# A change to a kernel

A Trainium2 kernel in raw Bass. Each change is traced through the code before it is run; then its result is given, and at the end why.

## The inputs

From the reference program:

~~~python
D_MODEL = 1024
BATCH = 1
SEQ = 256
DEPTH = 1
HEAD_DIM = 64
DILATED_GROUPS = ((128, 1), (512, 4), (2048, 16))
N_DIL = len(DILATED_GROUPS)
HEADS_PER_GROUP = 8
N_ATTN_HEADS = N_DIL * HEADS_PER_GROUP
ATTN_WIDTH = N_ATTN_HEADS * HEAD_DIM
ATTN_OUT_WIDTH = HEADS_PER_GROUP * HEAD_DIM
ATTN_BLOCK = 128
N_REL_BUCKETS = 32
REL_MAX_DISTANCE = 2048
D_INNER = 2 * D_MODEL
SSM_HEAD_DIM = 64
N_SSM_HEADS = D_INNER // SSM_HEAD_DIM
N_SSM_GROUPS = 4
HEADS_PER_SSM_GROUP = N_SSM_HEADS // N_SSM_GROUPS
D_STATE = 128
CONV_WIDTH = 4
SSD_CHUNK = 128
XBC_WIDTH = D_INNER + 2 * N_SSM_GROUPS * D_STATE
N_BRANCHES = 2
D_FF = -(-8 * D_MODEL // (3 * 256)) * 256
IN_PROJ_WIDTH = 3 * ATTN_WIDTH + D_INNER + XBC_WIDTH + N_SSM_HEADS + N_BRANCHES * D_MODEL
EPS = 1e-6
DEPTH_2 = 2
GRID_W = 64
CTX_LEN = 256
Q_BLOCK = 128
D_FF_2 = 2816
N_MOD = 9
ROPE_BASE = 10000.0
NEG = -1e30
A_HEADS = 8
A_KV_HEADS = 2
A_WINDOW = 128
B_HEADS = 4
B_V_DIM = 2 * HEAD_DIM
C_HEADS = 8
C_V = 64
def setup_inputs(seed=0):
    out = dict(first_inputs(seed))
    for name, value in second_inputs(seed + 1).items():
        if name != "x":
            out[name + "_2"] = value
    return out
def setup_inputs(seed=0):
    import zlib
    import numpy as np
    out = dict(_drawn_inputs(seed))
    spreads = {}
    factors = {'norm1_w': 3.155,
     'conv_b': 3.896,
     'ssm_norm_w': 5.359,
     'norm2_w': 4.305,
     'final_norm_w': 2.841,
     'a_q_norm_2': 8.0,
     'a_k_norm_2': 8.0,
     'a_sink_2': 8.0,
     'b_q_norm_2': 8.0,
     'b_k_norm_2': 8.0,
     'b_lambda_q1_2': 64.0,
     'b_lambda_k1_2': 64.0,
     'b_lambda_q2_2': 8.0,
     'b_lambda_k2_2': 8.0,
     'b_sub_norm_2': 6.444,
     'c_q_a_norm_2': 8.0,
     'c_kv_a_norm_2': 8.0,
     'c_w_uq_2': 3.077,
     'c_q_nope_norm_2': 8.0,
     'c_q_rope_norm_2': 8.0,
     'c_k_nope_norm_2': 8.0,
     'c_k_rope_norm_2': 8.0,
     'd_q_norm_2': 27.624,
     'd_k_norm_2': 30.631,
     'd_rpb_2': 41.036}
    for name, (base, spread) in spreads.items():
        noise = np.random.default_rng([zlib.crc32(name.encode()), seed]).standard_normal(out[name].shape)
        drawn = base * np.exp(spread * noise) if base else spread * noise
        out[name] = jnp.asarray(drawn.astype(out[name].dtype))
    for name, factor in factors.items():
        out[name] = (out[name] * factor).astype(out[name].dtype)
    return out
~~~

## The kernel

This version passes the check below. Parts that the changes do not touch are left out, as marked.

~~~python
from contextlib import ExitStack
import numpy as np
import concourse.bass as bass
from concourse import mybir
ALU = mybir.AluOpType
ACT = mybir.ActivationFunctionType
F32 = mybir.dt.float32
F32R = mybir.dt.float32r
AX = mybir.AxisListType
P = 128
S = 256
NT = S // P
D = 1024
KD = D // P
HD = 64
# ... lines 16 to 20 left out
HG = 8
# ... lines 22 to 25 left out
SH = DI // 64
# ... lines 27 to 29 left out
CONV = 4
XBC = DI + 2 * SG * 128
KX = XBC // P
FF = 2816
KF = FF // P
NMOD = 9
LAYERS = 2
CT = 8
# ... lines 38 to 41 left out
BANKS = 3
SIDE = 4
WT = 512
TW = 256
# ... lines 46 to 54 left out
GRID_W, WIN_COLS, WIN_ROWS = 64, 16, 8
# ... lines 56 to 58 left out
QR, KVR, ROPE = 768, 256, 32
# ... lines 60 to 92 left out
    col = np.arange(GRID_W)
# ... lines 94 to 120 left out
class Steps:
    def __init__(self, engine, sem):
        self.engine, self.sem, self.done = engine, sem, 0
    def __call__(self, instruction):
        instruction.then_inc(self.sem, 1)
        self.done += 1
        self.engine.wait_ge(self.sem, self.done)
# ... lines 128 to 130 left out
        mine = [(stage, i) for stage in stages for i in range(stage.n)]
        steps += [(a + (b - a) * (j + 0.5) / len(mine), n, j, *step) for j, step in enumerate(mine)]
    return [(stage, i) for _, _, _, stage, i in sorted(steps, key=lambda s: s[:3])]
def build(nc, W, consts, where, out):
    with ExitStack() as ctx:
# ... lines 136 to 172 left out
        psum = ctx.enter_context(nc.psum_tensor("psum", [P, 8, 512], F32))
# ... lines 174 to 178 left out
        def col(name, k=0, n=1):
            a = COLS[name][0] + k
            return cols[:, a:a + n]
# ... lines 182 to 189 left out
        evac_act, evac_dve = sem("banks_read_by_scalar"), sem("banks_read_by_vector")
        cols_in, ones_in, const_in, rel_in, ctx_in = (
            sem(n + "_landed") for n in ("columns", "ones", "constants", "rel_table", "context"))
# ... lines 193 to 241 left out
        bank_free = []
# ... lines 243 to 246 left out
        class Stream(Stage):
# ... lines 248 to 256 left out
            def bank(self, g):
                return (self.group + g) % BANKS
            def wait_bank(self, pe, g):
                if self.group + g >= BANKS:
                    pe.wait_ge(*bank_free[self.group + g - BANKS])
# ... lines 262 to 277 left out
        class LinearF(Stream):
            def __init__(self, weights, k_tiles, blocks, x, a, dest, func=ACT.Copy, scale=None, evacs=None,
                         evac=None, head=None, tail=None):
                self.place(weights)
                self.k_tiles, self.blocks, self.x, self.a = k_tiles, blocks, x, a
                self.w = a.stop - a.start
                self.dest, self.func, self.scale = dest, func, scale
                chunks = list(range(self.n))
                first, last = (chunks[:HALVED] if head else []), (chunks[-HALVED:] if tail else [])
                self.passes = [(c, half) for half in head or () for c in first]
                self.passes += [(c, None) for c in chunks[len(first):self.n - len(last)]]
                self.passes += [(c, half) for half in tail or () for c in last]
                self.second = [half for halves in (head, tail) if halves for half in halves[1:]]
                halved = [b for b in range(blocks) if last and b * k_tiles >= CT * last[0]]
                sums = [(b, None) for b in range(blocks - len(halved))] + [(b, half) for half in tail or () for b in halved]
                self.sum_at = {(b, half.start if half else None): g for g, (b, half) in enumerate(sums)}
                self.groups([evac] * len(sums) if evac else evacs or ["evac_act"] * blocks)
                self.n = len(self.passes)
                self.half0 = take("halves", len(first) + len(last))
                self.tail = tail or ()
# ... lines 298 to 323 left out
            def tensor(self, pe, i):
# ... lines 325 to 327 left out
                for q in range(CT * chunk, CT * (chunk + 1)):
# ... lines 329 to 336 left out
                    j, at0 = q % CT, self.a.start
# ... lines 338 to 344 left out
            def sums(self, b):
                return psum[:, self.bank(b), 0:self.w]
            def evac_scalar(self, act, step, i):
                for b in self.ended(i):
                    act.wait_ge(used, self.first + i + 1)
                    se.activation(self.dest[:, b, :], self.sums(b), self.func,
                                  scale=self.scale(b) if self.scale else 1.0).then_inc(evac_act, 1)
        class LinearT(Stream):
            def __init__(self, weights, k_tiles, width, x, tiles, dest, func=ACT.Copy, first_tile=0):
                self.place(weights)
                self.first_tile = first_tile
                self.k_tiles, self.width, self.x, self.tiles = k_tiles, width, x, tiles
                self.dest, self.func = dest, func
                self.each = self.size // width
                self.per = k_tiles // self.each
                self.groups(["evac_act"] * (len(tiles) * self.n // self.per))
            def tensor(self, pe, i):
                c, (b, part) = self.first + i, divmod(i, self.per)
                pe.wait_ge(lo_ready, c + 1)
                for n, t in enumerate(self.tiles):
# ... lines 365 to 367 left out
                    for j in range(self.each):
# ... lines 369 to 371 left out
                        last = self.product(psum[:, self.bank(g), 0:self.width], c,
                                            slice(j * self.width, (j + 1) * self.width), True,
                                            self.x[0][:, k, t * P:(t + 1) * P], self.x[1][:, k, t * P:(t + 1) * P],
                                            k == 0, k == self.k_tiles - 1)
                last.then_inc(used, 1)
            def evac_scalar(self, act, step, i):
                b, part = divmod(i, self.per)
                if part == self.per - 1:
                    act.wait_ge(used, self.first + i + 1)
                    for n, t in enumerate(self.tiles):
# ... lines 382 to 387 stand in the diff
                if i == 0:
                    keep_busy(pe, self.busy, SPARE_BANK)
                super().tensor(pe, i)
            def __init__(self, weights, k_tiles, x, a, gate, sums=True, tail=None):
                super().__init__(weights, k_tiles, KD, x, a, None, evac="evac_dve", tail=tail)
                self.gate, self.sums_squares = gate, sums
                self.read0 = counts["evac_dve"] - len(self.sum_at)
                if sums:
                    self.summed = [take("sums", 1) + 1 for _ in tail or (a,)]
            def evac_scalar(self, act, step, i): pass
            def evac_vector(self, dve, step, i):
                chunk, _, _, final = self.pass_of(i)
                at0 = self.a.start
                for k in self.ended(chunk):
# ... lines 402 to 408 left out
                    r, bank = resid[:, k, tokens], self.bank(g)
                    if self.gate is None:
                        last = ve.tensor_tensor(r, r, psum[:, bank, tokens.start - at0:tokens.stop - at0], ALU.add)
                    else:
                        layer, which = self.gate
                        for side in range(tokens.start // S, tokens.stop // S):
                            mine = slice(side * S, (side + 1) * S)
# ... lines 416 to 433 left out
        class Norm(Stage):
            def __init__(self, a, gain, shift, into=None, squares_at=None, summed=None, first_chunk=False,
                         busy=(0, 0)):
                self.busy = busy
                self.a, self.gain, self.shift, self.first_chunk = a, gain, shift, first_chunk
                self.in_place, self.squares_at = into is not None, squares_at
                self.sides = range(a.start // S, a.stop // S)
                n_sq = KD if squares_at is not None else 0
                self.sum0, self.vv0 = take("norm_sum", 1), take("norm_vv", 1 + KD)
                self.av0 = take("norm_av", n_sq + 1 + (0 if self.in_place else KD))
                self.rms0 = self.av0 + n_sq
                self.summed = take("sums", 1) + 1 if first_chunk else summed or counts["sums"]
                self.bank_read = counts["norms"]
                counts["norms"] = self.vv0 + 1
                self.normed0 = None if self.in_place else take("normed", KD)
                self.have = lambda k: []
# ... lines 450 to 468 left out
            def scalar(self, act, step, i):
                if self.squares_at is not None:
                    for k in range(KD):
                        for event in self.have(k):
                            act.wait_ge(*event)
# ... lines 474 to 480 left out
                se.activation(r, r, ACT.Exp, scale=-0.5).then_inc(norm_av, 1)
# ... lines 482 to 532 left out
        def modulated(layer, shift, scale, a, squares_at=None, summed=None, busy=(0, 0)):
# ... lines 534 to 536 left out
        class FfnUp(LinearF):
            def __init__(self, weights, tiles, a, pair, norms):
                super().__init__(weights, KD, 2 * tiles, normed, a, None, evacs=["evac_act", "evac_dve"] * tiles,
                                 head=[norm.a for norm in norms] if len(norms) > 1 else None)
                self.pair, self.norms = pair, norms
                self.hid0 = take("hidden", tiles)
# ... lines 543 to 551 left out
            def evac_scalar(self, act, step, i):
# ... lines 553 to 555 left out
                for b in self.ended(chunk):
                    raw, hi, _ = self.parts(b // 2)
                    if b % 2 == 0:
                        act.wait_ge(used, self.first + chunk + 1)
                        se.activation(raw, self.sums(b), ACT.Silu).then_inc(evac_act, 1)
                    else:
                        act.wait_ge(*bank_free[self.group + b])
                        se.copy(hi, raw).then_inc(hid_hi, 1)
            def evac_vector(self, dve, step, i):
# ... lines 565 to 567 left out
                for b in self.ended(chunk):
                    raw, hi, lo = self.parts(b // 2)
                    if b % 2 == 1:
                        dve.wait_ge(*bank_free[self.group + b - 1])
                        dve.wait_ge(used, self.first + chunk + 1)
                        ve.tensor_tensor(raw, raw, self.sums(b), ALU.mult).then_inc(evac_dve, 1)
                        dve.wait_ge(hid_hi, self.hid0 + b // 2 + 1)
                        ve.tensor_tensor(lo, raw, hi.bitcast(F32), ALU.subtract).then_inc(hid_ready, 1)
        def keep_busy(pe, times, bank=MOD_BANK):
# ... lines 577 to 582 left out
        TOK, CTX, ALL = slice(0, S), slice(S, 2 * S), slice(0, 2 * S)
# ... lines 584 to 617 left out
        class Setup(Stage):
            def sync(self, sp, i):
                for n, landed_half in enumerate(tokens_in):
                    mine = slice(n * KD // 2, (n + 1) * KD // 2)
                    sp.dma_start(resid[:, mine, TOK], W["x"][:, mine, :]).then_inc(landed_half, 16)
# ... lines 623 to 626 left out
                sp.dma_start(rowv[:], bass.AP(W["rowv"].tensor, 0, [[0, P], [1, N_ROWV]])).then_inc(const_in, 16)
            def scalar(self, act, step, i):
                act.dma_start(const[:, 0:2 * P], consts[:, 0:2 * P]).then_inc(ones_in, 16)
                act.dma_start(cols[:], W["cols"]).then_inc(cols_in, 16)
# ... lines 631 to 639 left out
        class FirstChunks(Stage):
            def sync(self, sp, i):
# ... lines 642 to 645 left out
                sp.dma_start(small[0:N_BUCKETS, 0:NG * HG], W["rel_bias"]).then_inc(rel_in, 16)
# ... lines 647 to 657 left out
        class Modulation(Stage):
            def __init__(self, rounds, ring):
                self.rounds, self.ring = rounds, ring
                self.n = rounds * (KD // 4 + 1) + 1
# ... lines 662 to 709 left out
            def vector(self, dve, step, i):
                r, k = self.at(i)
                nb = MOD_W // P
                if k < 0 and i > 0:
# ... lines 714 to 718 left out
                    ve.tensor_tensor(new, src, bias.to_broadcast([P, nb, 4, 2]), ALU.add).then_inc(mod_read, 1)
# ... lines 720 to 726 left out
            def __init__(self, vectors, after=()):
                self.after = after
                self.halves = [(layer, which, half) for layer, which in vectors for half in range(2)]
                self.round0 = take("half_rounds", len(self.halves))
                self.chunk0 = take("half_chunks", KD * len(self.halves))
                self.added = []
                for layer, which, _ in self.halves:
                    each = len(self.sides(layer, which))
                    self.added.append((take("half_adds", KD * each), each))
                self.n = (KD + 2) * len(self.halves)
# ... lines 737 to 857 left out
            def __init__(self):
                super().__init__(W["w_x"], KD, KX, normed, TOK, None, evacs=["evac_dve"] * KX)
# ... lines 860 to 883 left out
            def __init__(self, stage):
                self.stage = stage
# ... lines 886 to 893 left out
            def __init__(self):
                self.place(W["w_dt"])
                self.groups(["evac_act"])
# ... lines 897 to 909 left out
            def __init__(self, stage):
                self.stage = stage
# ... lines 912 to 1073 left out
        class Gating(Stage):
            n = 2 * SG + 1
            each = GW // P
            def __init__(self, z):
                self.z = z
# ... lines 1079 to 1089 left out
            def scalar(self, act, step, i):
# ... lines 1091 to 1100 left out
                if i == SG:
                    load_tables()
                    for half in range(2):
# ... lines 1104 to 1106 left out
                        se.activation(r, r, ACT.Exp, scale=-0.5).then_inc(gate_rstd, 1)
# ... lines 1108 to 1147 left out
            def __init__(self):
                self.stat = small[:, 128:128 + 12].rearrange("p (b n) -> p b n", b=3)
# ... lines 1150 to 1249 left out
        class BranchGate(LinearF):
            def __init__(self, weights, dest, nth):
                super().__init__(weights, KD, KD, normed, TOK, dest)
                self.nth = nth
            def evac_scalar(self, act, step, i):
                super().evac_scalar(act, step, i)
                if i == self.n - 1:
                    act.wait_ge(*bank_free[self.group + KD - 1])
                    se.activation(self.dest, self.dest, ACT.Sigmoid).then_inc(gate_done, 1)
        class SsmBranch(LinearF):
            def __init__(self):
                super().__init__(W["w_ssm_branch"], KI, KD, (ssm_hi, ssm_lo), TOK, None, evacs=["evac_dve"] * KD)
                self.ready = lambda k: (ssm_ready, k // Gating.each + 1)
# ... lines 1263 to 1269 left out
        class AttnBranch(LinearF):
            def __init__(self):
                super().__init__(W["w_attn_branch"], 4, KD, attn1, TOK, None, evacs=["evac_dve"] * KD)
                self.x = [t[:, 0:4, CTX] for t in normed]
                self.ready = lambda k: (a1_ready, 2)
# ... lines 1275 to 1278 left out
            def evac_vector(self, dve, step, i):
                dve.wait_ge(gate_done, 2)
                dve.wait_ge(used, self.first + i + 1)
                for b in self.ended(i):
# ... lines 1283 to 1285 left out
                    dve.wait_ge(*bank_free[self.group + b])
# ... lines 1287 to 1291 left out
        class LoadContext(Stage):
            def sync(self, sp, i):
                sp.wait_ge(merged_ready, KD)
                sp.wait_ge(mod_read, MOD_FIRST)
                sp.dma_start(resid[:, :, CTX], W["ctx"]).then_inc(ctx_in, 16)
        TT = 2 * NT
        TURN_BANK, SPARE_BANK = 7, 5
        def steps_of(*stages):
            return [(stage, i) for stage in stages for i in range(stage.n)]
        def beside(base, side, per=1):
            merged_steps, side = [], list(side)
            for j, step in enumerate(base):
                merged_steps.append(step)
                for _ in range(per):
                    if side and side[0][0] <= j:
                        merged_steps.append(side.pop(0)[1])
            return merged_steps + [step for _, step in side]
        hn_sq, hn_ms, hn_rstd, hn_done = (
            sem("heads_" + n) for n in ("squares_ready", "mean_ready", "rstd_ready", "normed"))
        class HeadItem:
            def __init__(self, x, heads, width, needs, to=None, gain=None, turn=None):
                self.x, self.heads, self.width, self.needs = x, heads, width, needs
                self.to, self.gain, self.turn = to if to is not None else x, gain, turn
        class HeadNorms(Stage):
            def __init__(self, items, space):
                self.items, self.n = items, len(items) + 2
                self.base = take("heads", len(items))
                self.space = space
                self.stat = small[:, 576:576 + 24].rearrange("p (b n) -> p b n", b=3)
            def done(self, j):
                return hn_done, self.base + j + 1
# ... lines 1323 to 1326 left out
            def scalar(self, act, step, i):
                if i < len(self.items):
                    it = self.items[i]
                    act.wait_ge(*it.needs)
# ... lines 1331 to 1333 left out
                if 1 <= i <= len(self.items):
# ... lines 1335 to 1337 left out
                    se.activation(stat, stat, ACT.Exp, scale=-0.5).then_inc(hn_rstd, 1)
# ... lines 1339 to 1372 left out
        class GainTables(Stage):
            def __init__(self, gains, cos, sin, width, tables):
                self.gains, self.cos, self.sin, self.width, self.tables = gains, cos, sin, width, tables
# ... lines 1376 to 1388 left out
        class TurnItem:
            def __init__(self, tiles, needs, out, scale=1.0, pair=False, busy=(0, SPARE_BANK)):
                self.busy = busy
                self.tiles, self.needs, self.out, self.scale, self.pair = tiles, needs, out, scale, pair
        class Turns(Stage):
            def __init__(self, items):
                self.items, self.n = items, len(items)
                self.base = take("turns", len(items))
                self.hi0 = take("turned_hi", sum(it.pair for it in items))
            def done(self, j):
                return tn_done, self.base + j + 1
            def psum(self, it):
                rows, n = it.tiles[0].shape[1], len(it.tiles) * P
                return psum[0:rows, TURN_BANK, 0:n]
            def tensor(self, pe, i):
                it = self.items[i]
                keep_busy(pe, *it.busy)
                for event in it.needs:
                    pe.wait_ge(*event)
# ... lines 1408 to 1412 left out
            def scalar(self, act, step, i):
# ... lines 1414 to 1419 left out
                se.activation(out, src, ACT.Copy, scale=it.scale).then_inc(tn_hi if it.pair else tn_done, 1)
            def vector(self, dve, step, i):
                it = self.items[i]
                if it.pair:
                    dve.wait_ge(tn_hi, self.hi0 + sum(a.pair for a in self.items[:i]) + 1)
                    hi, lo = it.out
                    src = self.psum(it)
                    if len(lo.shape) == 3:
                        src = src.rearrange("p (a n) -> p a n", a=lo.shape[1])
                    ve.scalar_tensor_tensor(out=lo, in0=src, scalar=it.scale, in1=hi.bitcast(F32),
                                            op0=ALU.mult, op1=ALU.subtract).then_inc(tn_done, 1)
        aa_scores, aa_max, aa_exp, aa_probs, aa_turned, aa_copied, aa_copied2, aa_pv, aa_out = (
# ... lines 1432 to 1439 stand in the diff
        class Attend(Stage):
            def __init__(self, units, s, turned, busy=(0, 0)):
                self.busy = busy
                self.units, self.n = units, len(units) + 3
                self.s, self.turned = s, turned
                self.base = take("pairs", len(units))
                self.stat = small[:, 128:128 + 16].rearrange("p (b n) -> p b n", b=4)
                self.joint0 = take("joint", 0)
                joint, single = take("joint", 0), take("single", 0)
                for u in units:
                    if u.lam is not None:
                        joint += 1
                    else:
                        single += 1
                    u.probs = (aa_probs, joint) if u.lam is not None else (aa_exp, self.base + units.index(u) + 1)
                    u.second = (aa_copied2, single)
                    u.read = (aa_max if u.bias is not None else aa_exp, self.base + units.index(u) + 1)
                counts["joint"], counts["single"] = joint, single
            def tensor(self, pe, i):
                if i < len(self.units):
                    u = self.units[i]
                    for event in u.needs:
                        pe.wait_ge(*event)
                    if i == 2:
                        keep_busy(pe, self.busy[0], SPARE_BANK)
                    if i >= 2:
                        pe.wait_ge(*self.units[i - 2].read)
                    for n, (q, stretches) in enumerate(u.maps):
                        at0 = 0
# ... lines 1469 to 1472 left out
                    if u.rows is not None:
                        turn, rows = u.rows
                        for n in range(2):
                            last = te.matmul(psum[:, 2 * (i % 2) + n, 0:rows[n].shape[1]], turn, rows[n],
                                             start=False, stop=True)
                    last.then_inc(aa_scores, 1)
                if 2 <= i < len(self.units) + 2:
                    j, u = i - 2, self.units[i - 2]
# ... lines 1481 to 1486 stand in the diff
                    for n in range(len(u.values)):
                        for k in range(len(u.values[n])):
                            last = te.transpose(psum[:, 4 + n, k * P:(k + 1) * P],
                                                self.s[:, j % 3, n, k * P:(k + 1) * P], ident)
                    last.then_inc(aa_turned, 1)
                if i >= 3:
                    j, u = i - 3, self.units[i - 3]
                    pe.wait_ge(aa_copied, self.base + j + 1)
                    pe.wait_ge(*u.second)
                    if j >= 1:
                        pe.wait_ge(aa_out, self.base + j)
                    at0 = 0
# ... lines 1499 to 1504 left out
            def scalar(self, act, step, i):
# ... lines 1506 to 1512 left out
                if i < len(self.units):
# ... lines 1514 to 1516 left out
                    for n in range(2):
                        s = self.s[:, i % 3, n, 0:w]
                        src, scale = (s, -1.0) if u.bias is not None else (psum[:, 2 * (i % 2) + n, 0:w], 1.0)
# ... lines 1520 to 1522 left out
            def vector(self, dve, step, i):
# ... lines 1524 to 1535 left out
                if i >= 3:
                    j, u = i - 3, self.units[i - 3]
                    dve.wait_ge(aa_pv, self.base + j + 1)
                    stat, sums = self.stat[:, j % 4, :], psum[:, 6, 0:P]
# ... lines 1540 to 1544 left out
                    last.then_inc(aa_out, 1)
# ... lines 1546 to 1564 left out
            def weights(self, dve, step, i):
# ... lines 1566 to 1573 left out
                ve.scalar_tensor_tensor(out=s[:, 0, 0:u.width], in0=s[:, 1, 0:u.width], scalar=stat[:, 3:4],
                                        in1=s[:, 0, 0:u.width], op0=ALU.mult, op1=ALU.add).then_inc(aa_probs, 1)
                step(ve.reciprocal(stat[:, 2:3], stat[:, 2:3]))
        BK, BV, AK, AV, BQ, AQ = 0, 512, 1024, 1152, 1280, 1792
        ab = at(0, TT, 2304)
        q2 = at(9216, 8, 512)
        k2 = at(13312, 5, 512)
        head_space = at(15872, 3, 512)
        s_ab = at(17408, 3, 2, 516)
        turned_ab = at(20504, 2, 2, 512)
        turn_tables = at(25088, 8, NT, HD)
        sub_sq = at(23576, 512)
        lam = small[:, 104:105]
        lam_tmp = small[:, 106:108]
        minus_sink = small[:, 108:116]
# ... lines 1589 to 1592 left out
        class Lambda(Stage):
# ... lines 1594 to 1597 left out
            def vector(self, dve, step, i):
# ... lines 1599 to 1602 left out
                ve.tensor_reduce(lam_tmp, lam_prod, AX.X, ALU.add).then_inc(lam_dots, 1)
                dve.wait_ge(lam_ready, 1)
                step(ve.tensor_tensor(lam, lam_tmp[:, 0:1], lam_tmp[:, 1:2], ALU.subtract))
                step(ve.tensor_scalar(lam, lam, -1.0, -(0.8 - 0.6), ALU.mult, ALU.add))
        no_mask = C("masks")[:, 3 * S:4 * S]
        def mask(n):
            start, step_to_zeros = where["masks"][0] + n * S, (3 - n) * S
# ... lines 1610 to 1632 stand in the diff
            n = 2
            def __init__(self, t, after):
                self.t, self.after = t, after
                self.base = take("sub", 1)
                self.y = ab[:, t, BQ:BQ + 512]
                self.r, self.fits, self.total, self.few = (
                    small[:, 600 + 16 * self.base + 4 * k:604 + 16 * self.base + 4 * k] for k in range(4))
            def scalar(self, act, step, i):
                if i == 0:
# ... lines 1642 to 1644 left out
                    se.activation(sub_sq, self.y, ACT.Square, scale=2.0 ** -20).then_inc(sub_squares, 1)
                else:
                    act.wait_ge(sub_ms, self.base + 1)
                    step(se.activation(self.r, self.r, ACT.Ln, scale=2.0 ** 40))
                    se.activation(self.r, self.r, ACT.Exp, scale=-0.5).then_inc(sub_rstd, 1)
            def vector(self, dve, step, i):
# ... lines 1651 to 1663 left out
                else:
# ... lines 1665 to 1668 left out
                    ve.tensor_tensor(y, y, r, ALU.mult).then_inc(sub_done, 1)
# ... lines 1670 to 1693 left out
        class SpreadKeys(Stage):
            def __init__(self, after):
                self.after = after
# ... lines 1697 to 1702 left out
        class GridLoad(Stage):
            n = NT * 4
            def __init__(self, after):
                self.after = after
                self.landed = take("bias", 16 * 32) + 16 * 32
            def sync(self, sp, i):
                if i == 0:
                    sp.wait_ge(*self.after)
                t, pair = divmod(i, 4)
# ... lines 1712 to 1717 left out
        def grid_pairs(t, needs):
            mine, units = slice(t * P, (t + 1) * P), []
            for j in range(4):
                units.append(Pair([(dq_t[a, j, mine], [dk_t[a, j, :]]) for a in (slice(0, HD), slice(HD, P))], mask(2),
                                  [[dv[:, kt, h * HD:(h + 1) * HD] for kt in range(TT)] for h in (2 * j, 2 * j + 1)],
                                  o_grid[:, t, j * P:(j + 1) * P].rearrange("p (n d) -> p n d", n=2),
                                  needs=needs if j == 0 else (),
                                  rows=(C("mirror64"), [grid_rows[:, h, t, :] for h in (2 * j, 2 * j + 1)])))
# ... lines 1726 to 1736 left out
        class Output(Stage):
            parts = ((0, 2), (2, 4), (4, 6), (6, 7), (7, 8))
            n = len(parts)
            def __init__(self, down):
                self.down = down
# ... lines 1742 to 1744 left out
            def tensor(self, pe, i):
                a, b = self.parts[i]
                pe.wait_ge(*bank_free[self.down.group + b - 1])
# ... lines 1748 to 1763 left out
        def ffn(up, down, tiles, a, pair, gate, norms, tail=None, sums=True):
# ... lines 1765 to 1769 left out
        norm1 = Norm(TOK, lambda k, s: col("norm1", k), None, squares_at=norm1_sq, first_chunk=True,
                     busy=(12, 10))
# ... lines 1772 to 1801 left out
        def in_order(*lists):
            segments.append([([Merged([step for steps in lists for step in steps])], 0, 1)])
        class Merged(Stage):
            def __init__(self, steps):
                self.steps, self.n = steps, len(steps)
# ... lines 1807 to 1814 left out
        def in_halves(down, layer, shift):
            return [modulated(layer, shift, shift + 1, half, summed=n)
                    for half, n in zip([half for c, half in down.passes if c == down.passes[-1][0]], down.summed)]
        def joined(down, norms, up_steps):
            steps = steps_of(down)
            return [*steps[:1 - HALVED], (norms[0], 0), *steps[1 - HALVED:], up_steps[0], (norms[1], 0), *up_steps[1:]]
        x_norm_first = modulated(0, 0, 1, TOK, squares_at=at(0, KD, S), busy=(0, 20))
        x_norm_first.have = lambda k: [(norm_vv, last_norm.vv0 + 2 + k)]
        up, down = ffn(W["w_gu10"], W["w_down10"], KF, ALL, hidden, (0, 2), [ctx_norm, x_norm_first], tail=(CTX, TOK))
        ctx_norm, x_norm = norms = in_halves(down, 0, 3)
# ... lines 1825 to 1836 stand in the diff
        cos_sin = lambda g, t: [tab[:, t, :] for tab in tables64[g]]
        def last_of(stage, group):
            return bank_free[stage.group + group]
        head_items = [HeadItem(heads_of(ab, t, BK, 8), 8, HD, last_of(c_k, t - 2), gain=row("bk")) for t in ctx_t]
        head_items += [HeadItem(heads_of(ab, t, AK, 2), 2, HD, last_of(c_a, t - 2), gain=row("ak")) for t in ctx_t]
        head_items += [HeadItem(heads_of(ab, t, BK, 8), 8, HD, last_of(x_k, t), turn=cos_sin("bk", t)) for t in x_t]
        head_items += [HeadItem(heads_of(ab, t, AK, 2), 2, HD, last_of(x_a, t), turn=cos_sin("ak", t)) for t in x_t]
        head_items += [HeadItem(heads_of(ab, t, BQ, 8), 8, HD, last_of(x_q, t), turn=cos_sin("bq", t)) for t in x_t]
# ... lines 1845 to 1899 stand in the diff
        norms2 = in_halves(ab_out, 0, 6)
        up2, down2 = ffn(W["w_gu20"], W["w_down20"], KF, ALL, hidden, (0, 8), norms2, tail=(CTX, TOK))
        norms1 = in_halves(down2, 1, 0)
        up1, down1 = ffn(W["w_gu11"], W["w_down11"], KF, ALL, hidden, (1, 2), norms1, tail=(TOK, CTX))
        x_norm, ctx_norm = cd_norms = in_halves(down1, 1, 3)
        tables = GainTables(("cqr", "ckr"), *rope32, ROPE, [tables32[g] for g in ("cqr", "ckr")])
        block1 = [*joined(ab_out, norms2, steps_of(up2)), *joined(down2, norms1, steps_of(up1)), *steps_of(tables)]
# ... lines 1907 to 1910 left out
        def projection(tiles, name, width, dest, first_tile=0):
# ... lines 1912 to 1931 left out
        head_items = [HeadItem(whole(cq, t, 0, QR), 1, QR, last_of(p_cq, t)) for t in x_t]
# ... lines 1933 to 1945 left out
        heads = HeadNorms(head_items, head_space_cd)
        spread = SpreadKeys(heads.done(9))
        turn_items = [TurnItem([cq[:, t, m * P:(m + 1) * P] for t in x_t], [heads.done(1)],
# ... lines 1949 to 1958 left out
        for tiles, dest, need in ((x_t, mk_x, 21), (ctx_t, mk_c, 23)):
            turn_items += [TurnItem([mk[:, t, (h + j) * MQ:(h + j + 1) * MQ] for j in range(2) for t in tiles],
                                    [heads.done(need), (kr_spread, 1)], dest[0:MQ, h:h + 2, :],
                                    busy=(10 if need == 21 and h == 0 else 0, 6)) for h in range(0, 8, 2)]
        first_needs = [bank_free[-1 - n] for n in range(BANKS)] + [(bias_in, grid_load.landed)]
        base = counts["turns"]
        units = grid_pairs(0, first_needs + [(tn_done, base + 14)]) + grid_pairs(1, [])
        units += mla_pairs(0, [(tn_done, base + 26)]) + mla_pairs(1, [])
        attend = Attend(units, s_cd, turned_cd)
# ... lines 1968 to 1970 left out
        turns = Turns(turn_items)
        u_q.ready = lambda k: turns.done(k)
        u_kv_x.ready = lambda k: turns.done(6 + k)
        h_steps, t_steps = steps_of(heads), steps_of(turns)
        head_places = (6, 7, 10, 11, 12, 13, 14, 15, 16, 17, 18, 19, 22, 23, 28, 29, 32, 33, 35, 36, 38, 39, 41, 42)
        turn_places = (14, 15, 16, 17, 18, 19, 20, 21, 25, 26, 31, 32, 38, 39, 41, 42, 43, 43)
        side = [*zip(head_places, h_steps), *zip(turn_places, t_steps), (30, (spread, 0))]
        side.sort(key=lambda placed: placed[0])
        base_steps = beside(steps_of(*cd_main), [(2 * n, step) for n, step in enumerate(steps_of(grid_load))])
        places = [n for n, (stage, _) in enumerate(base_steps) if stage is not grid_load]
        side = [(places[j], step) for j, step in side]
# ... lines 1982 to 1984 left out
        side = [(0, h_steps[24]), (1, h_steps[25])]
        side += [(2 + n // 2, t_steps[18 + n]) for n in range(8)]
        side += [(7, t_steps[26]), (11, t_steps[27]), (15, t_steps[28]), (18, t_steps[29])]
        in_order(beside(steps_of(attend), side, per=4))
# ... lines 1989 to 1992 left out
        up, down = ffn(W["w_gu21"], W["w_down21"], KF, TOK, hidden_x, (1, 8), [norm], sums=False)
        output = steps_of(Output(down))
        side = [((b * KF - 1) // CT + (2 if b < 7 else 1), step) for (_, b), step in zip(Output.parts, output)]
# ... lines 1996 to 2023 left out
def t_tiles(w, width, each=None):
# ... lines 2025 to 2041 left out
    c_q, c_dq, c_kv, c_kr, c_dk, c_dv = (cd[:, a:b] for a, b in zip([0, *cc[:-1]], cc))
    ab = x["ab_w_in_2"][0]
    aq = ab[:, :512].reshape(D, 2, 4, HD).transpose(0, 2, 1, 3).reshape(D, 512)
    ab = np.concatenate([aq, ab[:, 512:]], 1)
# ... lines 2046 to 2057 left out
        "w_abk": t_tiles(ab[:, 1280:], WT), "w_aba": t_tiles(ab[:, 1024:1280], TW),
        "w_abq": t_tiles(np.concatenate([ab[:, 512:1024], ab[:, :512]], 1), WT), "w_ab_out": f_tiles(x["ab_w_out_2"][0]),
# ... lines 2060 to 2094 left out
    W = {name: nc.dram_tensor("in_" + name, a.shape, F32, kind="ExternalInput").ap() for name, a in laid.items()}
# ... lines 2096 to 2099 left out
~~~

## The check

Each version is built for the chip and then run in the instruction-level simulator with its race detector on. The run must end, and the outputs must be finite and agree with the reference within bounds. A version can fail by a data race, a semaphore race, a deadlock, NaN or inf, wrong values, a read of memory that it has not written, or a refusal by the build. The simulator fills memory that was never written with NaN and refuses most reads of bytes that still belong to an earlier tile.

## Change 1, to the kernel above

~~~diff
--- before.py
+++ after.py
@@ -382,6 +382,16 @@
                         g = b * len(self.tiles) + n
                         se.activation(self.dest[:, t - self.first_tile, b * self.width:(b + 1) * self.width],
                                       psum[:, self.bank(g), 0:self.width], self.func).then_inc(evac_act, 1)
+        class LinearBeside(LinearT):
+            beside_banks = (5, 7)
+            second_bank_free = ()
+            def bank(self, g):
+                return self.beside_banks[g % 2]
+            def wait_bank(self, pe, g):
+                if g >= 2:
+                    pe.wait_ge(*bank_free[self.group + g - 2])
+                if g % 2 == 1:
+                    pe.wait_ge(*self.second_bank_free[g // 2])
         class IntoResid(LinearF):
             busy = 0
             def tensor(self, pe, i):
@@ -1432,8 +1442,9 @@
             sem("pair_" + n) for n in ("scores_ready", "max_ready", "exp_ready", "probs_ready", "probs_turned",
                                        "turned_copied", "second_turned_copied", "values_ready", "values_read"))
         class Pair:
-            def __init__(self, maps, bias, values, out, needs=(), minus_sink=None, lam=None, rows=None):
-                self.rows = rows
+            def __init__(self, maps, bias, values, out, needs=(), minus_sink=None, lam=None, rows=None,
+                         turn_needs=()):
+                self.rows, self.turn_needs = rows, turn_needs
                 self.maps, self.bias, self.values, self.out = maps, bias, values, out
                 self.needs, self.minus_sink, self.lam = needs, minus_sink, lam
                 self.width = sum(keys.shape[1] for keys in maps[0][1])
@@ -1481,6 +1492,8 @@
                     if j == 2:
                         keep_busy(pe, self.busy[1], SPARE_BANK)
                     pe.wait_ge(*u.probs)
+                    for event in u.turn_needs:
+                        pe.wait_ge(*event)
                     if j >= 1:
                         pe.wait_ge(aa_copied, self.base + j)
                         pe.wait_ge(*self.units[j - 1].second)
@@ -1610,23 +1623,23 @@
             return const[:, start:start + 2 * step_to_zeros].rearrange("p (m k) -> p m k", m=2)[:, :, 0:S]
         def heads_of(a, t, start, heads):
             return a[:, t, start:start + heads * HD].rearrange("p (h d) -> p h d", d=HD)
-        def ab_pairs(t, needs):
-            ctx_only = t >= NT
-            keys = slice(S, 2 * S) if ctx_only else slice(0, 2 * S)
-            key_tiles = range(NT, TT) if ctx_only else range(TT)
-            mine, b_units, a_units = slice(t * P, (t + 1) * P), [], []
-            for h in range(4):
-                rows = [slice(0, HD), slice(HD, P)]
-                b_units.append(Pair([(q2[a, h, mine], [k2[a, h, keys]]) for a in rows], None,
-                                    [[ab[:, kt, BV + h * P:BV + (h + 1) * P] for kt in key_tiles]],
-                                    ab[:, t, BQ + h * P:BQ + (h + 1) * P], lam=lam, needs=needs if h == 0 else ()))
-                bias = no_mask if ctx_only else mask(t)
-                a_units.append(Pair([(q2[a, 4 + h, mine], [k2[a, 4, keys]]) for a in rows], bias,
-                                    [[ab[:, kt, AV + side * HD:AV + (side + 1) * HD] for kt in key_tiles]
-                                     for side in range(2)],
-                                    ab[:, t, AQ:AQ + 512].rearrange("p (s h d) -> p s h d", s=2, d=HD)[:, :, h, :],
-                                    minus_sink=minus_sink[:, 2 * h:2 * h + 2]))
-            return b_units + a_units
+        def keys_of(t):
+            return (slice(S, 2 * S), range(NT, TT)) if t >= NT else (slice(0, 2 * S), range(TT))
+        both_rows = (slice(0, HD), slice(HD, P))
+        def difference_pairs(t, needs):
+            (keys, key_tiles), mine = keys_of(t), slice(t * P, (t + 1) * P)
+            return [Pair([(q2[a, h, mine], [k2[a, h, keys]]) for a in both_rows], None,
+                         [[ab[:, kt, BV + h * P:BV + (h + 1) * P] for kt in key_tiles]],
+                         ab[:, t, BQ + h * P:BQ + (h + 1) * P], lam=lam, needs=needs if h == 0 else ())
+                    for h in range(4)]
+        def sink_pairs(t, needs, turn_needs=()):
+            (keys, key_tiles), mine = keys_of(t), slice(t * P, (t + 1) * P)
+            return [Pair([(q2[a, 4 + h, mine], [k2[a, 4, keys]]) for a in both_rows], no_mask if t >= NT else mask(t),
+                         [[ab[:, kt, AV + side * HD:AV + (side + 1) * HD] for kt in key_tiles] for side in range(2)],
+                         ab[:, t, AQ:AQ + 512].rearrange("p (s h d) -> p s h d", s=2, d=HD)[:, :, h, :],
+                         minus_sink=minus_sink[:, 2 * h:2 * h + 2], needs=needs if h == 0 else (),
+                         turn_needs=turn_needs if h == 0 else ())
+                    for h in range(4)]
         sub_squares, sub_ms, sub_rstd, sub_done = (
             sem("sub_" + n) for n in ("squares_ready", "mean_ready", "rstd_ready", "normed"))
         class SubNorm(Stage):
@@ -1825,12 +1838,12 @@
         first = steps_of(up)
         first = [first[0], (last_norm, 0), *first[1:HALVED], (x_norm_first, 0), *first[HALVED:]]
         x_t, ctx_t = (0, 1), (2, 3)
-        ab_main = [
-            LinearT(W[name], KD, width, normed, tiles, ab[:, :, start:start + cols_n])
-            for tiles, name, width, start, cols_n in (
-                (ctx_t, "w_abk", WT, BK, 1024), (ctx_t, "w_aba", TW, AK, 256),
-                (x_t, "w_abk", WT, BK, 1024), (x_t, "w_aba", TW, AK, 256),
-                (x_t, "w_abq", WT, BQ, 1024), (ctx_t, "w_abq", WT, BQ, 1024))]
+        def ab_projection(kind, tiles, name, width, start, columns):
+            return kind(W[name], KD, width, normed, tiles, ab[:, :, start:start + columns])
+        ab_main = [ab_projection(kind, *what) for kind, *what in (
+            (LinearT, ctx_t, "w_abk", WT, BK, 1024), (LinearT, ctx_t, "w_aba", TW, AK, 256),
+            (LinearT, x_t, "w_abk", WT, BK, 1024), (LinearT, x_t, "w_aba", TW, AK, 256),
+            (LinearT, x_t, "w_abq", WT, BQ, 1024), (LinearBeside, ctx_t, "w_abq", WT, BQ, 1024))]
         c_k, c_a, x_k, x_a, x_q, c_q = ab_main
         for stage in ab_main:
             stage.ready = (ctx_norm if stage.tiles == ctx_t else x_norm).ready
@@ -1845,55 +1858,61 @@
         head_items += [HeadItem(heads_of(ab, t, AQ, 8), 8, HD, last_of(x_q, 2 + t), turn=cos_sin("aq", t)) for t in x_t]
         head_items += [HeadItem(heads_of(ab, t, BQ, 8), 8, HD, last_of(c_q, t - 2), gain=row("bq")) for t in ctx_t]
         head_items += [HeadItem(heads_of(ab, t, AQ, 8), 8, HD, last_of(c_q, t), gain=row("aq")) for t in ctx_t]
-        heads = HeadNorms(head_items, head_space)
+        head_pairs = [HeadNorms(head_items[n:n + 2], head_space) for n in range(0, len(head_items), 2)]
+        def head_done(n):
+            return head_pairs[n // 2].done(n % 2)
         def turn_two(start, m, tiles, need, dest, scale=1.0):
             return TurnItem([ab[:, t, start + (m + j) * P:start + (m + j + 1) * P] for j in range(2) for t in tiles],
-                            [heads.done(need)], dest, scale)
+                            [head_done(need)], dest, scale)
         side_of = {x_t: TOK, ctx_t: CTX}
         turn_items = []
         for tiles, first_head in ((ctx_t, 0), (x_t, 4)):
             turn_items += [turn_two(BK, m, tiles, first_head + 1, k2[:, m:m + 2, side_of[tiles]]) for m in (0, 2)]
-            turn_items += [TurnItem([ab[:, t, AK:AK + P] for t in tiles], [heads.done(first_head + 3)],
+            turn_items += [TurnItem([ab[:, t, AK:AK + P] for t in tiles], [head_done(first_head + 3)],
                                     k2[:, 4, side_of[tiles]])]
         for tiles, first_head in ((x_t, 8), (ctx_t, 12)):
             for start, need, m0 in ((BQ, first_head + 1, 0), (AQ, first_head + 3, 4)):
                 turn_items += [turn_two(start, m, tiles, need, q2[:, m0 + m:m0 + m + 2, side_of[tiles]], HD ** -0.5)
                                for m in (0, 2)]
         turns = Turns(turn_items)
-        h_steps, t_steps = steps_of(heads), steps_of(turns)
-        side = [(10 + j, h_steps[j]) for j in range(4)]
-        side += [(14, h_steps[4]), (15, h_steps[5])] + [(16, s) for s in t_steps[0:3]]
-        side += [(20, h_steps[6]), (20, h_steps[7])]
-        side += [(24, h_steps[8]), (24, h_steps[9])] + [(25, s) for s in t_steps[3:6]]
-        side += [(28, h_steps[10]), (28, h_steps[11]), (30, h_steps[12]), (30, h_steps[13])]
-        side += [(32, s) for s in t_steps[6:10]]
+        c_q.second_bank_free = (turns.done(7), turns.done(9))
+        h_steps, t_steps = [steps_of(pair) for pair in head_pairs], steps_of(turns)
+        side = []
+        for pair, first_place in ((0, 6), (1, 10), (2, 14), (3, 20), (4, 24)):
+            side += [(first_place + n, step) for n, step in enumerate(h_steps[pair])]
+        side += [*zip((11, 12, 14, 18, 19, 24), t_steps[0:6])]
+        side.sort(key=lambda placed: placed[0])
         tables = GainTables(("aq", "ak", "bq", "bk"), *rope64, HD, [tables64[g] for g in ("aq", "ak", "bq", "bk")])
         sums = ModulationSums([(0, which) for which in range(MOD_FIRST, 8)], [(a1_pv, NT * HG)])
         in_order(with_sums([*first, *steps_of(tables, Lambda()),
-                            *joined(down, norms, beside(steps_of(*ab_main), side))], (sums, 1)))
-        first_needs = [bank_free[-1 - n] for n in range(BANKS)] + [turns.done(9)]
-        units = []
-        for t in range(TT):
-            units += ab_pairs(t, first_needs if t == 0 else [turns.done(13)] if t == NT else [])
-        attend = Attend(units, s_ab, turned_ab, (6, 8))
-        subs = [SubNorm(t, (aa_out, attend.base + 8 * t + 4)) for t in range(TT)]
+                            *joined(down, norms, beside(steps_of(*ab_main[:-1]), side, per=2)), *t_steps[6:8]],
+                           (sums, 1)))
+        units = difference_pairs(0, [last_of(x_q, n) for n in range(1, 4)] + [turns.done(7)]) + difference_pairs(1, [])
+        units += sink_pairs(0, [turns.done(9)], [last_of(c_q, n) for n in (2, 3)]) + sink_pairs(1, [])
+        for t in (2, 3):
+            units += difference_pairs(t, [turns.done(13)] if t == NT else []) + sink_pairs(t, [])
+        attend = Attend(units, s_ab, turned_ab)
+        differences_end, sinks_end = (4, 8, 20, 28), (12, 16, 24, 32)
+        subs = [SubNorm(t, (aa_out, attend.base + differences_end[t])) for t in range(TT)]
         out_items = []
-        for t in range(TT):
-            for m in (4, 0):
-                at0 = AQ if m == 0 else BQ
-                need = (aa_out, attend.base + 8 * t + 8) if m == 0 else (sub_done, t + 1)
-                out_items.append(TurnItem([ab[:, t, at0 + j * P:at0 + (j + 1) * P] for j in range(4)], [need],
-                                          [n[:, m:m + 4, t * P:(t + 1) * P] for n in normed],
-                                          1.0 if m == 0 else col("b_sub"), pair=True,
-                                          busy=(5 if t == TT - 1 and m == 0 else 0, SPARE_BANK)))
+        for t, m in ((0, 4), (1, 4), (0, 0), (1, 0), (2, 4), (2, 0), (3, 4), (3, 0)):
+            at0 = AQ if m == 0 else BQ
+            need = (aa_out, attend.base + sinks_end[t]) if m == 0 else (sub_done, t + 1)
+            out_items.append(TurnItem([ab[:, t, at0 + j * P:at0 + (j + 1) * P] for j in range(4)], [need],
+                                      [n[:, m:m + 4, t * P:(t + 1) * P] for n in normed],
+                                      1.0 if m == 0 else col("b_sub"), pair=True,
+                                      busy=(5 if t == TT - 1 and m == 0 else 0, SPARE_BANK)))
         out_turns = Turns(out_items)
-        o_steps = steps_of(out_turns)
-        side = [(3 + n, step) for n, step in enumerate(h_steps[14:18])]
-        side += [(7 + n // 2, step) for n, step in enumerate(t_steps[10:14])]
-        for t in range(TT):
+        o_steps, q_steps = steps_of(out_turns), steps_of(c_q)
+        side = [*zip((0, 1, 2, 3, 4, 5, 6, 7), q_steps), *zip((0, 1, 2, 3), h_steps[5]), *zip((3, 4), t_steps[8:10]),
+                *zip((5, 6, 7, 8), h_steps[6]), *zip((8, 9, 10, 11), h_steps[7]), *zip((12, 12, 13, 14), t_steps[10:14])]
+        side += [(9, (subs[0], 0)), (10, (subs[0], 1)), (11, (subs[1], 0)), (15, (subs[1], 1))]
+        side += [*zip((16, 17, 18, 19), o_steps[0:4])]
+        for t in (2, 3):
             side += [(8 * t + 8, (subs[t], 0)), (8 * t + 9, (subs[t], 1)), (8 * t + 10, o_steps[2 * t])]
             side += [(8 * t + 12, o_steps[2 * t + 1])]
-        in_order(beside(steps_of(attend), side, per=2))
+        side.sort(key=lambda placed: placed[0])
+        in_order(beside(steps_of(attend), side, per=3))
         ab_out = IntoResid(W["w_ab_out"], KD, normed, ALL, (0, 5), tail=(CTX, TOK))
         ab_out.busy = 5
         ab_out.ready = lambda k: out_turns.done(2 * TT - 1)
~~~

### Trace

1. The diff, hunk by hunk.
 - New `LinearBeside(LinearT)`: PSUM banks 5 and 7 in place of the rotation over `BANKS = 3`. `wait_bank` waits on `bank_free` two groups back and, for odd g, on `second_bank_free[g // 2]`.
 - `Pair` gains `turn_needs`, and `Attend.tensor` waits on them before the transposes into banks 4 and 5.
 - `ab_pairs` is split into `difference_pairs` (one value list, bank 4) and `sink_pairs` (two lists, banks 4 and 5).
 - `ab_main`: the last entry `c_q` becomes `LinearBeside`.
 - One `HeadNorms` becomes eight of two items. They share `head_space` and `small[:, 576:600]`.
 - `c_q` leaves the main block. Its steps, head pairs 5 to 7 and turns 8 to 13 now run beside `attend`, `per=3`. The `busy` of `attend` is dropped.
 - Units, sub-norms and output turns are reordered, with new `aa_out` counts.

2. Size of `c_q`. `LinearT` has `each = size // width` and `per = k_tiles // each`. The size line is left out, but the new places fix it. Pair 0 (needs `c_k` groups 0 and 1) starts at 6, pair 1 (needs `c_a`) at 10, pair 2 (`x_k`) at 14, pair 3 (`x_a`) at 20 and pair 4 (`x_q`) at 24. That fits 8, 2, 8, 2, 8 steps, so each=2 and per=4 at width 512. Eight places are also given to `q_steps`. So `c_q` has n=8 and four groups: steps 0 to 3 are b=0 with g=0,1; steps 4 to 7 are b=1 with g=2,3. The banks are 5, 7, 5, 7.

3. Units against banks. Scores use banks `2 * (i % 2) + n`, 0 to 3. Units 0 to 7 are difference pairs, turned in bank 4 only; PV sums are in bank 6. Is bank 5 free for `c_q`? `Attend(units, s_ab, turned_ab)` has busy (0, 0), so it asks no filler matmuls of bank 5. The first bank-5 transpose is unit 8 at i=10, and `[last_of(c_q, n) for n in (2, 3)]` guards it. Bank 5 closes on this line.

4. First scores: `last_of(x_q, n) for n in range(1, 4)` waits for the last three evacuations of `x_q`, which cover banks 0 to 2. `turns.done(7)` covers q2 for heads 0 to 3, and turns 0 to 5 cover k2. Closed.

5. Counts. Order is diff(0), diff(1), sink(0), sink(1), then diff and sink for t=2 and t=3. Ends for differences are 4, 8, 20, 28; for sinks 12, 16, 24, 32. These match `differences_end` and `sinks_end`. Output item 7 is (3, 0), so `out_turns.done(2 * TT - 1)` is still the last. Closed.

6. Merged order beside attention. `side.sort` is stable and `q_steps` comes first in the list. `beside` emits base step j and then up to three side steps with place at most j:
 - j=0: attend 0, q0, h5[0]
 - j=1: attend 1, q1, h5[1]
 - j=2: attend 2, q2, h5[2]
 - j=3: attend 3, q3, h5[3], t8
 - j=4: attend 4, q4, t9
 - j=5: attend 5, q5, h6[0]
 - j=7: attend 7, q7, h6[2]
 No place holds more than three steps, so nothing slides.

7. Bank 7, first use by `c_q`: g=1 waits for `second_bank_free[0] = turns.done(7)`. Turns 6 and 7 are in the preceding segment (`*t_steps[6:8]`). The wait can be met, so q0 proceeds.

8. Bank 7, second use. At q4, `divmod(4, 4)` gives b=1, part=0, and the tile loop takes g=2 and g=3. Product k=0 of g=3 is issued in this step with `k == 0` as its start flag, so its bank wait belongs before it, in q4. The call is in a left-out line, but a later wait would no longer guard the first write. `wait_bank(pe, 3)` waits `bank_free[group + 1]`, which q3's scalar evacuation gives, and `second_bank_free[1] = turns.done(9)`.

9. Can `turns.done(9)` arrive? `done(j)` is `tn_done, self.base + j + 1`, so it needs ten items. Turns 0 to 8 give nine. The tenth is the scalar copy of turn 9 (`.then_inc(tn_hi if it.pair else tn_done, 1)`, with pair false), which reads what the tensor engine transposes for turn 9. In step 6 that transpose is t9, behind q4 in the same tensor stream.

10. Could another increment make the tenth? `out_turns` items increment `tn_done` too, but the first is at place 16, far behind q4 on the tensor engine. Could the tensor engine pass the wait? The Trainium skill's TensorE page lets only LDWEIGHTS be pulled ahead; MATMULs stay in program order, and a transpose is a MATMUL there. The `wait_ge` in q4 is in front of t9. `Merged` is given one list of steps, and `beside` gives no separate order per engine. So q4 waits for t9 and t9 is behind q4: a cycle.

11. Is t8 ordered against the evacuation of g=1? t8 writes bank 7 right after q3, and its `needs` is `[head_done(11)]`. That event depends on the scalar's h5[2] and the vector's h5[3], not by any printed line on the scalar copy of g=1 in q3. A chain could run through weight preparation in left-out lines. A race is possible here, and would be earlier than q4 in time.

12. Head pairs: each new `HeadNorms` has local i of 0 to 3 and two items. Whether slots of the three-deep space are protected between instances depends on left-out lines around the square write. Scalar h1[0] and h1[1] precede t0, so no turn orders them behind pair 0. Open, possible only.

13. Needs of h6 and h7: `last_of(c_q, t - 2)` are groups 0 and 1, from q3, before h6[0] at 5. `last_of(c_q, t)` are groups 2 and 3, from q7, before h7[0] at 8. These orders would work if q4 could run.

14. `ab_out` follows in the group numbering, and its bank waits name groups of `c_q` instead of users of banks 0 to 2. `out_turns.done(7)` comes after `aa_out` 32, hence after every score read. Closed.

15. Weighing. The possible bank-7 race of step 11 and the slot question of step 12 depend on hidden lines and timing. The wait of q4 on `turns.done(9)`, with turn 9 later in the same tensor stream, cannot be met on any schedule. The forecast is a deadlock at attention step 4, with a data race on bank 7 as the second possibility.

Verdict before the run: it deadlocks (chance of passing: 5 in 100).

### Result

The version failed with a data race.

~~~text
PsumBankConflict: PSUM bank conflict (core 0): PE WRITE(psum) and the earlier Activation READ(psum) both use PSUM bank 7, partitions 0-31, and nothing orders them: the earlier instruction is Activation instruction #745 and engine PE is only synchronized with Activation instructions through #743.
Prior Instruction I-19687 : ACT Activation out=[dt.float32@arena_set+8192:[[26112, 128], [1, 512]]] in=[dt.float32@psum_set+3584:[[4096, 128], [1, 512]], 0, 1, 0] func=ActivationFunctionType.Copy  update:S[banks_read_by_scalar]++1
Current Instruction I-9855 :  PE Matmult wait:S[turned_copied]>=8 out=[dt.float32@psum_set+3584:[[4096, 128], [1, 128]]] in=[dt.float32@const_set+1280:[[1920, 128], [1, 128]], dt.float32@arena_set+1792:[[26112, 128], [1, 128]]] start_tensor_calc=True stop_tensor_calc=True is_transpose=True tile_size=(128, 128) tile_position=(0, 0) 
~~~

## Trying a fix

Step 11: turn 8 (source 1792 is `AQ`, tile 0) overwrites bank 7 while Activation #745 copies group 1 to 8192. It needs that evacuation; `turned_copied>=8` covers only turns 0 to 7. Steps 8 to 10 show a second fault: turn 9 must precede q4.

~~~diff
--- before.py
+++ after.py
@@ -1877,4 +1877,5 @@
         turns = Turns(turn_items)
         c_q.second_bank_free = (turns.done(7), turns.done(9))
+        turn_items[8].needs.append(last_of(c_q, 1))
         h_steps, t_steps = [steps_of(pair) for pair in head_pairs], steps_of(turns)
         side = []
@@ -1905,5 +1906,5 @@
         out_turns = Turns(out_items)
         o_steps, q_steps = steps_of(out_turns), steps_of(c_q)
-        side = [*zip((0, 1, 2, 3, 4, 5, 6, 7), q_steps), *zip((0, 1, 2, 3), h_steps[5]), *zip((3, 4), t_steps[8:10]),
+        side = [*zip((0, 1, 2, 3, 4, 5, 6, 7), q_steps), *zip((0, 1, 2, 3), h_steps[5]), *zip((3, 3), t_steps[8:10]),
                 *zip((5, 6, 7, 8), h_steps[6]), *zip((8, 9, 10, 11), h_steps[7]), *zip((12, 12, 13, 14), t_steps[10:14])]
         side += [(9, (subs[0], 0)), (10, (subs[0], 1)), (11, (subs[1], 0)), (15, (subs[1], 1))]
~~~

Turn 8 now waits for group 1's copy, which q3 allows. Turn 9 has place 3, slides to attention step 4 under `per=3`, and still precedes q4, so `turns.done(9)` can arrive. Turn 10 follows `turn_needs` on group 3. No count or space changes. The remaining risk is the shared head slots and weight preparation in left-out lines, for head pairs 6 and 7 and q4 to q7. Chance of passing: 80 in 100.

The patched version passed the check.

The pass confirms that the two edits together give the orders the check needs; the patched version was not run on a chip. The appended wait cures the race, since turn 8 now follows the read of its bank. The place of turn 9 was not tested alone, so the hang behind the race is likely, not proven. The new banks and the moved work stay.

## Why change 1 failed

The rule is in the message and in the Trainium skill's PSUM page: two engines on one bank and quadrant must be ordered. Before the change `c_q` rotated over banks 0 to 2, and these turns had bank 7 without it.

The likely second fault has its own rule: a wait must not stand ahead, in one engine's stream, of the work that its last count needs.

A chip could be harmed by the race: an overlap raises `PSUM_COLLISION`, and an early transpose overwrites an unread sum (not run).

The trace in hindsight. Step 15 went wrong. Step 11 had the exact pair and noted that it comes before q4, yet step 15 ranked it below the hang as one that would "depend on hidden lines and timing". The checker needs no unlucky timing; it asks whether a wait orders the two.

Step 11 also left room for an order through weight preparation. The printed conditions of `HeadNorms.scalar` show that h5[3] has no scalar work, so the last scalar work of that pair, h5[2], stands before q3's copies. The message closes it: whatever order weight preparation gave, PE is only synchronized with Activation through #743, and the copy is #745.

The cycle in steps 8 to 10 fits the printed order. It probably stood in the failing version behind the race, but it was not run alone, and the call of `wait_bank` is not printed. In the patched version turn 9 is emitted at j=4 ahead of q4. The slot question of step 12 stayed open; the patched version keeps those lines and passed the simulator.

To carry over. When a projection is moved onto a PSUM bank that another stage uses, check both directions of every hand-over in merged order: the other stage's next write must be ordered after the projection's evacuation, by its own wait or by an earlier one in its engine's stream (as turn 10 is through `turn_needs`), just as the projection's writes must be ordered after the other stage's reads. If two faults are found, the one met first in the engine's stream is likely the one reported.
